# A change to a kernel

A Trainium2 kernel in raw Bass. Each change is traced through the code before it is run; then its result is given, and at the end why.

## The inputs

From the reference program:

~~~python
D_MODEL = 1024
BATCH = 1
SEQ = 256
DEPTH = 2
HEAD_DIM = 64
Q_BLOCK = 128
ROPE_THETA = 10000.0
NORM_EPS = 1e-6
NEG_INF = -1e30
MACARON_WEIGHT = 0.5
FFN_DIM = 2816
MEM_LEN = 256
XA_HEADS = 4
XA_HEAD_DIM = D_MODEL // XA_HEADS
MLA_HEADS = 4
MLA_Q_LORA = 192
MLA_KV_LORA = 128
MLA_NOPE_DIM = 64
MLA_ROPE_DIM = 32
MLA_V_DIM = 64
NSA_HEADS = 4
NSA_CMP_LEN = 32
NSA_CMP_STRIDE = 16
NSA_CMP_HIDDEN = 256
NSA_SEL_LEN = 64
NSA_SEL_BLOCKS = 8
NSA_SEL_Q_BLOCK = 64
NSA_WINDOW = 256
NSA_FORCE_SCORE = 1e4
FOX_HEADS = 4
S5_WIDTH = 256
S5_GROUP = 16
S5_GROUPS = S5_WIDTH // S5_GROUP
S5_STATE = 64
S5_DT_MIN = 1e-3
S5_DT_MAX = 1e-1
N_MIXERS = 4
GROUP_WIDTH = 256
MIX_WIDTH = N_MIXERS * GROUP_WIDTH
MLA_IN = MLA_Q_LORA + MLA_KV_LORA + MLA_ROPE_DIM
NSA_IN = NSA_HEADS * HEAD_DIM + 6 * HEAD_DIM + 3 * NSA_HEADS
FOX_IN = 3 * FOX_HEADS * HEAD_DIM + FOX_HEADS
S5_IN = S5_WIDTH
IN_WIDTH = MLA_IN + NSA_IN + FOX_IN + S5_IN
~~~

The reference program's inputs, by name, type and shape:

~~~text
x: float32 [1, 256, 1024]
mem: float32 [1, 256, 1024]
ffn1_pre_g: float32 [2, 1024]
ffn1_w_gate: float32 [2, 1024, 2816]
ffn1_w_up: float32 [2, 1024, 2816]
ffn1_w_down: float32 [2, 2816, 1024]
ffn1_post_g: float32 [2, 1024]
mix_pre_g: float32 [2, 1024]
mix_w_in: float32 [2, 1024, 2032]
mla_q_norm_g: float32 [2, 192]
mla_w_uq: float32 [2, 192, 384]
mla_kv_norm_g: float32 [2, 128]
mla_w_ukv: float32 [2, 128, 512]
nsa_cmp_pos: float32 [2, 2, 32, 64]
nsa_phi_w1: float32 [2, 2, 2048, 256]
nsa_phi_b1: float32 [2, 2, 256]
nsa_phi_w2: float32 [2, 2, 256, 64]
nsa_gate_b: float32 [2, 12]
fox_f_b: float32 [2, 4]
s5_lambda_re: float32 [2, 16, 64]
s5_lambda_im: float32 [2, 16, 64]
s5_log_dt: float32 [2, 16]
s5_b_re: float32 [2, 16, 64, 16]
s5_b_im: float32 [2, 16, 64, 16]
s5_c_re: float32 [2, 16, 16, 64]
s5_c_im: float32 [2, 16, 16, 64]
s5_d: float32 [2, 16, 16]
s5_glu_w: float32 [2, 256, 256]
s5_glu_b: float32 [2, 256]
mix_group_g: float32 [2, 4, 256]
mix_w_out: float32 [2, 1024, 1024]
mix_post_g: float32 [2, 1024]
xa_pre_g: float32 [2, 1024]
xa_mem_g: float32 [2, 1024]
xa_w_q: float32 [2, 1024, 1024]
xa_w_kv: float32 [2, 1024, 2048]
xa_w_o: float32 [2, 1024, 1024]
xa_post_g: float32 [2, 1024]
ffn2_pre_g: float32 [2, 1024]
ffn2_w_gate: float32 [2, 1024, 2816]
ffn2_w_up: float32 [2, 1024, 2816]
ffn2_w_down: float32 [2, 2816, 1024]
ffn2_post_g: float32 [2, 1024]
~~~

## The kernel

This version passes the check below. Parts that the changes do not touch are left out, as marked.

~~~python
from contextlib import ExitStack
import numpy as np
import concourse.bass as bass
from concourse import mybir
F32 = mybir.dt.float32
F32R = mybir.dt.float32r
ALU = mybir.AluOpType
ACT = mybir.ActivationFunctionType
AX = mybir.AxisListType
DEPTH, S, D, F = 2, 256, 1024, 2816
P = 128
TT = S // P
KT = D // P
UC = 256
UNIT = KT * UC
FU = F // UC
# ... lines 17 to 22 left out
G5, C5, ST5 = 16, 16, 64
PAIRS = G5 // 2
C2 = 2 * C5
CH = 4
NCH = S // CH
# ... lines 28 to 30 left out
I_CQ, I_CKV, I_KPE, I_NQ = 0, 192, 320, 352
I_KC, I_VC, I_KSL, I_VSL, I_KW, I_VW, I_G = 608, 672, 736, 800, 864, 928, 992
I_FQ, I_FK, I_FV, I_FF, I_S5, I_END = 1004, 1260, 1516, 1772, 1776, 2032
# ... lines 34 to 41 stand in the diff
M_O = M_Q + 4
N_MID = M_O + 4
SLOTS = 3
N_UNITS = 2 * 3 * FU + N_MID
FFN_AT = (0, 3 * FU + N_MID)
def slot_of(u, l):
    return (u + l * N_UNITS) % SLOTS, u // SLOTS, sum(v - 3 * FU not in PHI_UNITS for v in range(u % SLOTS, u, SLOTS))
SLOT_USES = [len(range(s, N_UNITS, SLOTS)) for s in range(SLOTS)]
SPLITS = [sum(v - 3 * FU not in PHI_UNITS for v in range(s, N_UNITS, SLOTS)) for s in range(SLOTS)]
_at = 0
def _cols(n):
    global _at
    _at += n
    return _at - n
C_FFN1, C_MIX, C_XA, C_MEM, C_FFN2, C_GRP = (_cols(KT) for _ in range(6))
C_GLUB, C_PHIB, C_QN, C_KVN = _cols(2), _cols(4), _cols(2), _cols(1)
C_LR, C_LI, C_LDT = (_cols(PAIRS) for _ in range(3))
C_POS, C_GB, C_FB = _cols(2 * CMP_KT), _cols(3 * H), _cols(H)
# ... lines 60 to 66 stand in the diff
K_CNEG, K_C01 = _cols(TT * NC_CMP), _cols(TT * NC_CMP)
K_NCC, K_NSS, K_MCC, K_MSS = _cols(TT * HD), _cols(TT * HD), _cols(TT * MLA_R), _cols(TT * MLA_R)
K_MJ, K_MQ, K_HALF, K_FOLD = _cols(CH + 1), _cols(NCH), _cols(3), _cols(NC_CMP)
# ... lines 70 to 97 left out
def program(nc, x, memory, weights, cols, mats, post, consts, out, mem_scratch):
    ctx = ExitStack()
    with ctx:
# ... lines 101 to 113 left out
        pmat = sb("pmat", NMAT)
# ... lines 115 to 124 left out
        zone = sb("zone", 8192)
        rope_t = sb("rope_t", 1024)
        st = sb("st", 160)
        small = sb("small", 576)
        PS = ctx.enter_context(nc.psum_tensor("PS", [P, 8 * 512], F32))
        def bank(b, n=1):
            return PS[:, b * 512:(b + n) * 512]
        def v3(ap_, how_, **kw):
            return ap_.rearrange(how_, **kw)
        ident = con[:, K_ID:K_ID + P]
# ... lines 135 to 161 left out
        s_b4 = [v3(zone[:, i * 1024:(i + 1) * 1024], "p (g n) -> p g n", g=PAIRS) for i in range(2)]
        s_t0 = v3(zone[:, 2048:3072], "p (g r c) -> p g r c", g=PAIRS, r=CH)
        s_cs = [v3(zone[:, 3072 + i * 512:3584 + i * 512], "p (g q) -> p g q", g=PAIRS) for i in range(2)]
        s_c = [v3(zone[:, 4096 + i * 1280:5376 + i * 1280], "p (g j c) -> p g j c", g=PAIRS, j=CH + 1)
# ... lines 166 to 218 left out
        sem, growth = {}, {}
# ... lines 220 to 228 left out
        unit_done = [signal(f"unit_done{s}", SLOT_USES[s]) for s in range(SLOTS)]
        for name, n in dict(
# ... lines 231 to 233 left out
                gu_half=2 * FU, tanh_done=4 * FU, gate_out=4 * FU, hid_done=4 * FU, hid_t=2 * FU, hid_hi_done=2 * FU, hid_split=2 * FU,
                dt_done=1, expo_ready=1, ang_ready=1, trig_done=1, s5_c_done=1, s5_w_done=1,
                proj_done=9, proj_half=4, s5_us=1, s5_u_dve=1, s5_t=1, s5_lb_act=1, s5_lb_dve=1, s5_k=1, s5_kd=1,
# ... lines 237 to 271 left out
            def at(self, name, n):
                return sem[name], self.l * growth[name] + n + CREDIT.get(name, 0)
# ... lines 274 to 283 left out
        def ffn_unit(l, f, role, i=0):
            du, i0 = dict(first=(0, 0), second=(1, 0), a=(2, 1), b=(3, 1), down=(4, 0), last=(3 * FU - 1, 0))[role]
            s, n, ns = slot_of(FFN_AT[f] + du, l)
            return s, i + (n - i0), i + (ns - i0)
        FILL = [0, 16, 32, 40, 48, 56, 60]
# ... lines 289 to 302 left out
        def y_done(l, q):
            s, n, _ = (ffn_unit(l, 0, "last"), mid(l, M_OUT + 3), mid(l, M_O + 3), ffn_unit(l, 1, "last"))[q]
            return unit_done[s], n + 1
# ... lines 306 to 313 left out
            return vn[:, g - 1, t] if g in (1, 2) else (vm if g == 0 else vf)[:, t, hh]
        s1 = v3(bank(2, 2), "p (h s) -> p h s", h=H)
# ... lines 316 to 322 stand in the diff
        hid_f = hid_hi[:, :].bitcast(F32)
        w_f = [w[:, :].bitcast(F32) for w in w_hi]
        block = ctx.enter_context(nc.Block())
        @block.sync
        def _(sp):
# ... lines 328 to 330 left out
            for l in range(DEPTH):
                E = Engine(sp, "sp", l)
                def load(s, unit):
                    sp.dma_start(raw[s][:, :], weights[l * N_UNITS + unit]).then_inc(sem[raw_in[s]], 16)
                def ffn_loads(f):
# ... lines 336 to 339 left out
                    if l == 0 and f == 0:
                        quarter, half = UNIT // 4, UNIT // 2
                        sp.dma_start(raw[0][:, 0:quarter], weights[0][:, 0:quarter]).then_inc(s_first, 16)
                        sp.dma_start(raw[0][:, quarter:half], weights[0][:, quarter:half]).then_inc(s_second, 16)
                        sp.dma_start(raw[0][:, half:], weights[0][:, half:]).then_inc(sem[raw_in[0]], 16)
                        sp.dma_start(raw[1][:, 0:half], weights[1][:, 0:half]).then_inc(s_third, 16)
                        sp.dma_start(raw[1][:, half:], weights[1][:, half:]).then_inc(sem[raw_in[1]], 16)
# ... lines 347 to 358 left out
                for m in range(N_MID):
                    s, n, ns = mid(l, m)
                    if m - SLOTS in PHI_UNITS:
                        sp.wait_ge(*E.at(unit_done[s], n))
# ... lines 363 to 369 left out
                    sp.wait_ge(sem["h_done"], DEPTH * growth["h_done"] + CREDIT["h_done"] - 2 + t + q)
# ... lines 371 to 373 left out
        def _(pool):
# ... lines 375 to 383 left out
            half = con[:, K_HALF:K_HALF + 1]
# ... lines 385 to 412 left out
                def tt(o, a, b, op):
                    E.step(g.tensor_tensor(o, a, b, op))
# ... lines 415 to 536 left out
        def _(act):
            a = nc.scalar
            for l in range(DEPTH):
                E, N = Engine(act, "act", l), Engine(act, "act", l + 1)
                def split(s, n, ns):
                    act.wait_ge(*E.at(unit_done[s], n))
                    act.wait_ge(*E.at(raw_in[s], n * 16 + 16))
                    for c_ in (slice(0, UNIT // 2), slice(UNIT // 2, UNIT)):
                        a.activation(w_hi[s][:, c_], raw[s][:, c_], ACT.Copy).then_inc(sem[hi_done[s]], 1)
                def next_split(s):
                    act.wait_ge(*N.at(unit_done[s], 0))
                    act.wait_ge(*N.at(raw_in[s], 16))
                    for c_ in (slice(0, UNIT // 2), slice(UNIT // 2, UNIT)):
                        a.activation(w_hi[s][:, c_], raw[s][:, c_], ACT.Copy).then_inc(sem[hi_done[s]], 1)
                def split_mid(m):
                    split(*mid(l, m))
# ... lines 553 to 572 left out
                def fill_hi(p):
                    n, fi, gc = PRE[p]
                    for k in range(KT):
                        act.wait_ge(*E.at("xt_ready", XT_AT[p] + k + 1))
                        a.activation(xh3[:, k], row_tile(k), ACT.Copy, scale=pcol[:, gc + k:gc + k + 1]).then_inc(sem["x_hi_done"], 1)
                def fill_hi_of(p, t, ks):
                    n, fi, gc = PRE[p]
                    for k in ks:
                        act.wait_ge(*E.at("xt_ready", XT_AT[p] + KT * t + k + 1))
                        a.activation(xh3[:, k, t * P:(t + 1) * P], tok_tile(t, k), ACT.Copy,
                                     scale=pcol[:, gc + k:gc + k + 1]).then_inc(sem["x_hi_done"], 1)
                def tanh_of(f, i, t):
                    n = PRE[3 * f][0]
                    if t == 0:
                        act.wait_ge(*E.at("gu_half", i + (f * FU + 1)))
                    else:
                        s, n_, _ = ffn_unit(l, f, "second") if isinstance(i, int) and i == 0 else ffn_unit(l, f, "b", i)
                        act.wait_ge(*E.at(unit_done[s], n_ + 1))
# ... lines 591 to 594 left out
                def hid_to_hi(f, i, to):
                    act.wait_ge(*E.at("hid_t", i + (f * FU + 1)))
                    a.activation(to, bank(6), ACT.Copy).then_inc(sem["hid_hi_done"], 1)
                def ffn_piece(f, i, last):
# ... lines 599 to 601 left out
                    if l == 0 and f == 0 and isinstance(i, int) and i == 1:
                        act.wait_ge(b_t, 1)
                        a.activation(zone[:, 0:2048], PS[:, 0:4 * 512], ACT.Copy).then_inc(b_tc, 1)
                        act.wait_ge(b_tc, 1)
                        act.dma_start(mem_scratch, zone[:, 0:2048]).then_inc(s_memst, 16)
                    split(*ffn_unit(l, f, "last") if last else ffn_unit(l, f, "a", i + 1))
                    tanh_of(f, i, 1)
                    if not last:
                        split(*ffn_unit(l, f, "b", i + 1))
# ... lines 611 to 619 stand in the diff
                        tanh_of(f, 0, 1)
                        act.wait_ge(s_mem, 16)
# ... lines 622 to 624 left out
                    else:
                        split(*ffn_unit(l, f, "a", 1))
# ... lines 627 to 634 stand in the diff
                    hid_to_hi(f, FU - 1, x_hi[:, 0:2 * S])
                def load_gain(n):
# ... lines 637 to 639 left out
                if l == 0:
                    act.wait_ge(s_con0, 16)
                    a.activation(st[:, 0:1], ident[:, 0:1], ACT.Copy)
                    act.wait_ge(x_in[0], 32)
                    fill_hi_of(0, 0, range(1))
                    for q in range(4):
                        act.wait_ge(*((s_first, 16), (s_second, 16), E.at(raw_in[0], 16), E.at(raw_in[0], 16))[q])
                        c_ = slice(q * UNIT // 4, (q + 1) * UNIT // 4)
                        a.activation(w_hi[0][:, c_], raw[0][:, c_], ACT.Copy).then_inc(sem[hi_done[0]], 1)
                        fill_hi_of(0, 0, range(q + 1, q + 2))
                    fill_hi_of(0, 0, range(5, 6))
                    for q in range(2):
                        act.wait_ge(*((s_third, 16) if q < 1 else E.at(raw_in[1], 16)))
                        c_ = slice(q * UNIT // 2, (q + 1) * UNIT // 2)
                        a.activation(w_hi[1][:, c_], raw[1][:, c_], ACT.Copy).then_inc(sem[hi_done[1]], 1)
                    fill_hi_of(0, 0, range(6, KT))
                    h_square(0, 0)
                    a.activation(dt_, pcol[:, C_LDT:C_LDT + PAIRS], ACT.Exp).then_inc(sem["dt_done"], 1)
                else:
                    fill_hi_of(0, 0, range(6))
                    h_square(0, 0)
                    a.activation(dt_, pcol[:, C_LDT:C_LDT + PAIRS], ACT.Exp).then_inc(sem["dt_done"], 1)
                    fill_hi_of(0, 0, range(6, KT))
                ffn_first(0)
                if l == 0:
                    act.dma_start(pmat[:, :], mats[0]).then_inc(s_pmat, 16)
# ... lines 666 to 670 left out
                a.activation(magj, laj, ACT.Exp)
                act.wait_ge(*E.at("ang_ready", 1))
                E.step(a.activation(proj[:, 0:552], nsa_q[:, 0:552], ACT.Abs))
                quarter = con[:, K_HALF + 2:K_HALF + 3]
                a.activation(snj, nsa_q[:, 0:40], ACT.Sin)
# ... lines 676 to 681 stand in the diff
                ffn_piece(0, FU - 1, True)
                ffn_tail(0)
# ... lines 684 to 686 left out
                fill_hi_of(1, 0, range(6))
                h_square(1, 0)
                fill_hi_of(1, 0, (6, 7))
                fill_hi_of(1, 1, range(6))
                def evac(g, t):
                    if t == 0:
                        act.wait_ge(*E.at("proj_half", g + 1))
                    else:
                        s, n, _ = mid(l, 2 * g + 1 if g else 0)
                        act.wait_ge(*E.at(unit_done[s], n + 1))
                    if g == 0:
                        act.wait_ge(*E.at("rstd_done", RSTD[N_PM] + t + 1))
                    r_, at = rstd[N_PM][:, t:t + 1], 0
                    for lo, hi in IN_GROUPS[g]:
                        src = bank(t if g else (4, 1)[t])[:, at:at + hi - lo]
                        at += hi - lo
                        if lo == I_FF:
                            to = flog[:, t]
                        elif lo == I_FV:
                            to, src = vf[:, t, :, 0:HD], v3(src, "p (h d) -> p h d", h=H)
                        else:
                            to = pr3[:, t, lo:hi]
                        i = a.activation(to, src, ACT.Copy, scale=r_)
                    i.then_inc(sem["proj_done"], 1)
                evac(0, 0)
                fill_hi_of(1, 1, (6, 7))
                h_square(1, 1)
                load_gain(1)
                split_mid(2)
                act.wait_ge(*E.at("s5_us", 1))
# ... lines 717 to 739 stand in the diff
                evac(1, 1)
                act.wait_ge(*E.at("proj_done", 5))
# ... lines 742 to 748 left out
                evac(2, 0)
# ... lines 750 to 753 left out
                a.activation(ckv_t, bank(7)[:, 0:S], ACT.Copy, scale=pcol[:, C_KVN:C_KVN + 1]).then_inc(sem["mla_t1c"], 1)
# ... lines 755 to 761 left out
                a.activation(vm[:, :, :, 0:HD], kvp[:, :, :, HD:2 * HD], ACT.Copy).then_inc(sem["mla_nope"], 1)
# ... lines 763 to 765 left out
                a.activation(s_tmp[0], bank(4), ACT.Copy).then_inc(sem["s5_yc"], 1)
                act.wait_ge(s_memst, 16)
                act.dma_start(zone[:, 2048:4096], mem_scratch).then_inc(sem["mem_in"], 16)
                act.wait_ge(*E.at("s5_ga", 1))
                a.activation(s_tmp[2], s_tmp[1], ACT.Tanh, scale=GELU_S).then_inc(sem["s5_th"], 1)
                evac(3, 0)
                act.wait_ge(*E.at("mla_t2", 1))
                a.activation(qk_a[0:MLA_D, 0:H * S], bank(2, 2)[0:MLA_D], ACT.Copy).then_inc(sem["mla_qt"], 1)
# ... lines 774 to 782 left out
                def attention_t(g):
                    act.wait_ge(*E.at("att_t", POS[g] + 1))
                    a.activation(probs_t[:, 0:1024], bank(5, 2), ACT.Copy).then_inc(sem["att_tc_act"], 1)
                def evac_kv(q):
                    s, n, _ = mid(l, KV_UNITS[q])
                    act.wait_ge(*E.at(unit_done[s], n + 1))
                    if q == 4:
                        act.wait_ge(*E.at("x_split", FILL[FI_MEM] + KT))
# ... lines 791 to 804 left out
                def mixer_hi(ks):
                    for k in ks:
                        a.activation(xh3[:, k], group_tile(k), ACT.Copy, scale=pcol[:, C_GRP + k:C_GRP + k + 1]).then_inc(sem["x_hi_done"], 1)
# ... lines 808 to 810 left out
                                     scale=pcol[:, C_MEM + k:C_MEM + k + 1]).then_inc(sem["x_hi_done"], 1)
# ... lines 812 to 820 left out
                for half in range(2):
                    s, n, _ = mid(l, N_IN - 2 + half)
                    act.wait_ge(*E.at(unit_done[s], n + 1))
# ... lines 824 to 827 left out
                for i_ in range(2):
                    i = a.activation(s_tmp[1][:, i_ * S:(i_ + 1) * S], bank(5)[:, i_ * S:(i_ + 1) * S], ACT.Tanh,
                                     scale=0.5, bias=half_b[:, i_:i_ + 1])
                i.then_inc(sem["s5_zt"], 1)
                act.wait_ge(*E.at("gate_x", 1))
                a.activation(gates, gates, ACT.Tanh, scale=0.5).then_inc(sem["gate_th"], 1)
                attention(0)
                act.wait_ge(*E.at("fox_x", 1))
                a.activation(f_b2, f_a, ACT.Exp).then_inc(sem["fox_e"], 1)
                act.wait_ge(*E.at("fox_e", 1))
                a.activation(f_a, f_b2, ACT.Ln, bias=1.0).then_inc(sem["fox_ln"], 1)
                split_mid(10)
                evac_kv(0)
# ... lines 841 to 846 stand in the diff
                                     scale=-1.0 / SCALE[3])
                i.then_inc(sem["fox_nc"], 1)
                evac_kv(2)
                act.wait_ge(*E.at("fox_tq", 1))
                a.activation(qk_a[0:HD, 0:H * S], bank(6, 2)[0:HD], ACT.Copy).then_inc(sem["fox_qt"], 1)
                split_mid(14)
                evac_kv(3)
                attention(3)
# ... lines 855 to 867 stand in the diff
                act.wait_ge(*E.at("s5_out", 1))
                for k in range(2):
                    a.activation(s5_tiles[0][:, k], s_out[:, k], ACT.Copy).then_inc(sem["x_hi_done"], 1)
                split_mid(21)
                act.wait_ge(*E.at("phi_x", 1))
                a.activation(v3(hx2, "p (a n) -> p a n", n=NC_CMP), v3(hx2, "p (a n) -> p a n", n=NC_CMP),
                                 ACT.Tanh, scale=GELU_S).then_inc(sem["phi_th"], 1)
# ... lines 875 to 878 left out
                a.activation(vct[0:NC_CMP], bank(5)[0:NC_CMP, 64:128], ACT.Copy, scale=0.5).then_inc(sem["phi_c"], 1)
# ... lines 880 to 884 left out
                a.activation(cp, cp, ACT.Exp).then_inc(sem["cmp_e"], 1)
                attention_t(2)
                act.wait_ge(*E.at("cmp_t", 1))
                a.activation(probs_t[0:NC_CMP, 0:1024], bank(6, 2)[0:NC_CMP], ACT.Copy).then_inc(sem["cmp_tc"], 1)
# ... lines 889 to 907 left out
                def xa_out(q):
                    act.wait_ge(*E.at("xo", q + 1))
                    a.activation(work[:, q * 512:(q + 1) * 512], bank(XO_BANK[q]), ACT.Copy).then_inc(sem["xoc"], 1)
                for q in range(4):
                    m = M_Q + q
                    split_mid(m + 2)
                    s, n, _ = mid(l, m)
                    act.wait_ge(*E.at(unit_done[s], n + 1))
                    a.activation(proj[:, q * 512:(q + 1) * 512], bank(4 + q % 2), ACT.Copy).then_inc(sem["xq_done"], 1)
                    if q:
                        xa_exp(q - 1)
                def xa_hi(q):
                    act.wait_ge(*E.at("xoc", q + 1))
                    a.activation(x_hi[:, q * 512:(q + 1) * 512], work[:, q * 512:(q + 1) * 512], ACT.Copy).then_inc(sem["x_hi_done"], 1)
# ... lines 922 to 955 left out
        def _(dve):
            v = nc.vector
            for l in range(DEPTH):
                E, N = Engine(dve, "dve", l), Engine(dve, "dve", l + 1)
                def tt(o, x_, y_, op):
                    return v.tensor_tensor(o, x_, y_, op)
                def stt(o, x_, s_, y_, op0, op1):
                    return v.scalar_tensor_tensor(out=o, in0=x_, scalar=s_, in1=y_, op0=op0, op1=op1)
                def split(s, n, ns):
                    for q in range(2):
                        c_ = slice(q * UNIT // 2, (q + 1) * UNIT // 2)
                        dve.wait_ge(*E.at(hi_done[s], ns * 2 + q + 1))
                        last = tt(w_lo[s][:, c_], raw[s][:, c_], w_f[s][:, c_], ALU.subtract)
                    last.then_inc(sem[split_done[s]], 1)
# ... lines 970 to 975 left out
                def split_mid(m):
                    split(*mid(l, m))
# ... lines 978 to 985 left out
                def fill_lo(p):
                    n, fi, gc = PRE[p]
                    for k in range(KT):
                        dve.wait_ge(*E.at("x_hi_done", FILL[fi] + k + 1))
                        stt(xl3[:, k], row_tile(k), pcol[:, gc + k:gc + k + 1], x_f[:, k],
                                ALU.mult, ALU.subtract).then_inc(sem["x_split"], 1)
                def fill_lo_of(at, p, t, ks):
                    n, fi, gc = PRE[p]
                    c_ = slice(t * P, (t + 1) * P)
                    for k in ks:
                        dve.wait_ge(*at("x_hi_done", FILL[fi] + KT * t + k + 1))
                        stt(xl3[:, k, c_], tok_tile(t, k), pcol[:, gc + k:gc + k + 1], x_f[:, k, c_],
                                ALU.mult, ALU.subtract).then_inc(sem["x_split"], 1)
# ... lines 999 to 1002 left out
                def h_update(q, t, j):
# ... lines 1004 to 1006 left out
                    stt(h3[:, t, c_], w3[:, t, c_], rstd[n][:, t:t + 1], h3[:, t, c_],
                        ALU.mult, ALU.add).then_inc(sem["h_done"], 1)
# ... lines 1009 to 1029 left out
                def gate_of(f, i, t):
                    at = (2 * f * FU + t) + i * 2
                    dve.wait_ge(*E.at("tanh_done", at + 1))
                    stt(f_g[:, t], f_th[:, t], 1.0, bank(4 + t)[:, 0:UC], ALU.add, ALU.mult).then_inc(sem["gate_out"], 1)
# ... lines 1034 to 1041 left out
                def ffn_piece(f, i, last):
                    split(*ffn_unit(l, f, "down", i - 1))
                    gate_of(f, i, 0)
                    hid_to_lo(f, i - 1, hid_lo[:, :], hid_f)
                    split(*ffn_unit(l, f, "last") if last else ffn_unit(l, f, "a", i + 1))
                    gate_of(f, i, 1)
                    if not last:
# ... lines 1049 to 1056 stand in the diff
                    if l == 0 and f == 0:
                        dve.wait_ge(b_ss, 1)
                        v.tensor_scalar(ss[N_QM], ss[N_QM], 1.0 / D, EPS, ALU.mult, ALU.add).then_inc(b_var, 1)
# ... lines 1060 to 1064 left out
                if l == 0:
                    fill_lo_of(E.at, 0, 0, range(1))
# ... lines 1067 to 1086 left out
                fill_lo_of(E.at, 1, 1, range(KT))
                split_mid(2)
                s, n, _ = mid(l, 1)
                dve.wait_ge(*E.at(unit_done[s], n + 1))
# ... lines 1091 to 1115 stand in the diff
                tt(s_tmp[0], bank(4), cs, ALU.mult)
                tt(s_tmp[1], bank(5), sn, ALU.mult)
                tt(s_tmp[2], bank(5), cs, ALU.mult)
                E.step(tt(s_tmp[3], bank(4), sn, ALU.mult))
                split_mid(5)
                tt(s_tmp[0], s_tmp[0], s_tmp[1], ALU.add)
                E.step(tt(s_tmp[2], s_tmp[2], s_tmp[3], ALU.subtract))
                v.tensor_tensor_scan(s_tmp[1], kc2[:, :], s_tmp[0], 0.0, ALU.mult, ALU.add)
# ... lines 1124 to 1137 left out
                tt(s_x[1][:, :, 1:NCH + 1], tgq[0], tgq[2], ALU.add).then_inc(sem["s5_x"], 1)
                split_mid(6)
                dve.wait_ge(*E.at("proj_done", 5))
                gb = v3(pcol[:, C_GB:C_GB + 3 * H], "p (b h) -> p b h", b=3)
                tt(gates, v3(pr3[:, :, I_G:I_FQ], "p t (b h) -> p t b h", b=3), bc(gb, 1, TT), ALU.add).then_inc(sem["gate_x"], 1)
# ... lines 1143 to 1162 left out
                tt(k_tok[:, :, :, HD + R2:], bc(r2[:, :, 0, 0:R2], 2, H), bc(r1[:, :, 0, R2:], 2, H), ALU.add).then_inc(sem["mla_tok"], 1)
# ... lines 1164 to 1171 left out
                stt(s_tmp[3], s_tmp[2], 1.0, s_tmp[0], ALU.add, ALU.mult).then_inc(sem["s5_g"], 1)
# ... lines 1173 to 1196 left out
                            x_f[:, k], ALU.mult, ALU.subtract).then_inc(sem["x_split"], 1)
# ... lines 1198 to 1234 left out
                def mixer_lo(n_):
                    dve.wait_ge(*E.at("x_hi_done", FILL[FI_MO] + 2 * n_ + 2))
                    for k in MO_ORDER[2 * n_:2 * n_ + 2]:
                        stt(xl3[:, k], group_tile(k), pcol[:, C_GRP + k:C_GRP + k + 1], x_f[:, k],
                            ALU.mult, ALU.subtract).then_inc(sem["x_split"], 1)
# ... lines 1240 to 1269 left out
                v.tensor_scalar(s5_r, bank(5)[:, 264:264 + TT], 1.0 / 256, EPS, ALU.mult, ALU.add).then_inc(sem["s5_var"], 1)
# ... lines 1271 to 1277 left out
                dve.wait_ge(*E.at("proj_done", 7))
# ... lines 1279 to 1281 left out
                dve.wait_ge(*E.at("s5_var", 1))
                attention_max(3)
# ... lines 1284 to 1293 stand in the diff
                dve.wait_ge(*E.at("grp_sq", 1))
                variance([(grp(ss, 0, 3, 2), 256)])
                split_mid(20)
                group_norm(0, 0, 3, 2)
                dve.wait_ge(*E.at("x_hi_done", FILL[FI_MO] + 2))
                for k in range(2):
                    tt(s5_tiles[1][:, k], s_out[:, k], s5_tiles[0][:, k].bitcast(F32), ALU.subtract).then_inc(sem["x_split"], 1)
# ... lines 1301 to 1310 left out
                stt(hx, hx2, 1.0, hx, ALU.add, ALU.mult).then_inc(sem["phi_hid"], 1)
# ... lines 1312 to 1335 left out
                tt(mo[:, :, 1], mo[:, :, 1], v3(bank(5), "p (t h d) -> p t h d", t=TT, h=H), ALU.add).then_inc(sem["cmp_done"], 1)
# ... lines 1337 to 1360 left out
                def xa_lo(q):
                    dve.wait_ge(*E.at("x_hi_done", FILL[FI_XO] + q + 1))
                    tt(x_lo[:, q * 512:(q + 1) * 512], work[:, q * 512:(q + 1) * 512],
                           x_hi[:, q * 512:(q + 1) * 512].bitcast(F32), ALU.subtract).then_inc(sem["x_split"], 1)
# ... lines 1365 to 1404 left out
        def _(pe):
# ... lines 1406 to 1408 left out
            for l in range(DEPTH):
                E = Engine(pe, "pe", l)
                def mm(o, a_, b_, first, last):
                    return t_.matmul(o, a_, b_, start=first, stop=last)
# ... lines 1413 to 1419 left out
                def unit_feature(s, n, ns, o, fill=None):
                    pe.wait_ge(*E.at(split_done[s], ns + 1))
                    for j in range(2):
                        for k in range(KT):
                            if fill is not None and j == 0:
                                pe.wait_ge(*E.at("x_split", FILL[fill] + k + 1))
# ... lines 1426 to 1428 left out
                    i.then_inc(sem[unit_done[s]], 1)
                def unit_rows(s, ns, tiles, first, last, between=None):
# ... lines 1431 to 1454 left out
                    i.then_inc(sem[unit_done[s]], 1)
# ... lines 1456 to 1471 left out
                                i.then_inc(sem["xt_ready"], 1)
                def row_scale(p):
# ... lines 1474 to 1476 left out
                    for t in range(TT):
                        i = mm(bank(6)[:, t * P:(t + 1) * P], rstd[n][:, t:t + 1].to_broadcast([P, P]), ident, True, True)
# ... lines 1479 to 1491 stand in the diff
                            pe.wait_ge(*E.at(split_done[s], k // 2))
                        q = half * KT // 2 + k
                        if fill is not None:
                            pe.wait_ge(*E.at("x_split", FILL[fill] + KT * t + q + 1))
                        w = slice(k * 2 * UC, (k + 1) * 2 * UC)
                        i = three([((xh3[:, q, c_], xl3[:, q, c_]), (w_hi[s][:, w], w_lo[s][:, w]))], bank(4 + t),
                                  q == 0, q == KT - 1)
                    return i
                def hid_transposed(f, i):
                    pe.wait_ge(s_con, 16)
                    pe.wait_ge(*E.at("hid_done", i * 2 + (2 * f * FU + 2)))
                    for j in range(2):
                        for t in range(TT):
                            o = t_.transpose(bank(6)[:, j * S + t * P:j * S + (t + 1) * P], f_hid[:, t, j * P:(j + 1) * P], ident)
                    o.then_inc(sem["hid_t"], 1)
                def gate_up(f, i):
                    (a_, an, ans), (b_, bn, bns) = (ffn_unit(l, f, r, i) for r in ("a", "b"))
                    for t in range(TT):
                        pe.wait_ge(*E.at("hid_done", i * 2 + (2 * f * FU + t - 1)))
# ... lines 1511 to 1522 stand in the diff
                        if l == 0 and p == 0:
                            pe.wait_ge(x_in[t], 32 if t == 0 else 16)
                        pe.wait_ge(s_con0, 16)
                        pe.wait_ge(*E.at("h_done", 3 * p - 2 + (1 + k // 4 if t else 0)))
                        t_.transpose(tok_tile(t, k), h3[:, t, k * P:(k + 1) * P], ident).then_inc(sem["xt_ready"], 1)
                def gate_up_first(f):
                    p, fill = 3 * f, (FI_F1, FI_F2)[f]
                    a_, b_ = ffn_unit(l, f, "first"), ffn_unit(l, f, "second")
                    keep_clock(7, 2)
                    rows_of(p, 0, range(6))
# ... lines 1533 to 1543 stand in the diff
                    pe.wait_ge(*E.at("hid_split", i + (f * FU + 1)))
                    between = (lambda: hid_transposed(f, FU - 1)) if not last and isinstance(i, int) and i == FU - 2 else None
                    unit_rows(s, ns, last_hid_tiles if last else hid_tiles, first, last, between)
                def mem_transposed():
                    pe.wait_ge(b_xn, 2)
                    mem_t = v3(PS[:, 0:4 * 512], "p (k s) -> p k s", k=KT)
                    for k in range(KT):
                        for t in range(TT):
                            i = t_.transpose(mem_t[:, k, t * P:(t + 1) * P], mem3[:, t, k * P:(k + 1) * P], ident)
                    i.then_inc(b_t, 1)
# ... lines 1554 to 1567 left out
                def first_rows_half(t, ks):
                    s, _, ns = mid(l, 0)
                    pe.wait_ge(*E.at(split_done[s], ns + 1))
                    for k in ks:
                        pe.wait_ge(*E.at("x_split", FILL[FI_MIX] + KT * t + k + 1))
# ... lines 1573 to 1577 left out
                def group_half(g, t, half):
                    s, _, ns = mid(l, 2 * g + half)
                    w = sum(b - a_ for a_, b in IN_GROUPS[g])
                    if half == 0 and 2 * g + t > 2:
                        pe.wait_ge(*E.at("proj_done", 2 * g + t))
# ... lines 1583 to 1587 left out
                    if t == 1:
                        i.then_inc(sem[unit_done[s]], 1)
# ... lines 1590 to 1602 left out
                for j in range(2):
                    for k in range(KT):
                        if j == 0:
                            if k == KT // 2:
                                rows_of(1, 1, (6, 7))
                            pe.wait_ge(*E.at("x_split", FILL[FI_MIX] + KT + k + 1))
                        i = three([((w_hi[s][:, k * UC + j * P:k * UC + (j + 1) * P],
                                     w_lo[s][:, k * UC + j * P:k * UC + (j + 1) * P]), (xh3[:, k], xl3[:, k]))],
                                  bank(5)[:, j * S:(j + 1) * S], k == 0, k == KT - 1)
                i.then_inc(sem[unit_done[s]], 1)
# ... lines 1613 to 1627 stand in the diff
                        i = t_.transpose(bank(4 + 2 * q + g // 4)[:, (g % 4) * P:(g % 4 + 1) * P],
                                         s_w[q][:, g].rearrange("p j c -> p (j c)"), ident)
# ... lines 1630 to 1633 left out
                for q in range(2):
                    for g in range(PAIRS):
                        i = mm(bank(4 + q)[:, g * NCH:(g + 1) * NCH], s_lb[:, q, g], s_u[:, g], True, True)
# ... lines 1637 to 1699 left out
                def phi_unit(q):
                    s, n, _ = mid(l, PHI_UNITS[q])
                    j, half = q // 2, q % 2
# ... lines 1703 to 1737 left out
                def out_rows(q, t, js):
                    s, _, ns = mid(l, M_OUT + q)
# ... lines 1740 to 1907 left out
                s, _, ns = mid(l, M_OUT + 3)
# ... lines 1909 to 1967 left out
def pack(inputs):
# ... lines 1969 to 1977 left out
        at = l * N_UNITS
# ... lines 1979 to 2024 left out
    for l in range(DEPTH):
# ... lines 2026 to 2044 left out
        for q in range(G5):
            pair, e = q // 2, q % 2
            rows, at = slice(e * ST5, (e + 1) * ST5), pair * C2 + e * C5
            m[rows, W_BR + at:W_BR + at + C5] = g["s5_b_re"][l, q]
# ... lines 2049 to 2057 stand in the diff
            "mats": mats, "post": post, "consts": constants()}
def kernel(**inputs):
    import concourse.bacc as bacc
# ... lines 2061 to 2069 left out
~~~

## The check

Each version is built for the chip and then run in the instruction-level simulator with its race detector on. The run must end, and the outputs must be finite and agree with the reference within bounds. A version can fail by a data race, a semaphore race, a deadlock, NaN or inf, wrong values, a read of memory that it has not written, or a refusal by the build. The simulator fills memory that was never written with NaN and refuses most reads of bytes that still belong to an earlier tile. The race detector takes semaphore waits and drains, with what follows from them, as order. Queue order serves between TensorE's matmuls and transposes, except in the row-tile case below; on another engine it does not order a compute instruction's write after an earlier compute instruction's read, whatever the distance. It also counts as data races, when nothing orders them, two engines on one PSUM bank and 32-partition quadrant, reads included; two matmuls from different row tiles of one tiling mode into one bank and quadrant; and two Pool instructions in which different Q7 cores both read or both write the same 16 partitions, the cores being counted from each operand's start partition. A wait on an engine's compute instruction covers its earlier compute instructions. Most reads of SBUF or PSUM bytes last written under another tensor's name are refused, padding included.

## Change 1, to the kernel above

~~~diff
--- before.py
+++ after.py
@@ -34,8 +34,8 @@
 IN_GROUPS = [[(I_KC, I_KW)], [(I_CQ, I_NQ), (I_KW, I_FQ), (I_FF, I_S5)], [(I_NQ, I_KC), (I_FQ, I_FK)],
              [(I_FK, I_FV), (I_FV, I_FF)]]
 N_IN = 2 * len(IN_GROUPS)
-PHI_UNITS = [N_IN + i for i in (3, 5, 8, 10)]
-KV_UNITS = [N_IN + i for i in (0, 1, 2, 4, 6, 7, 9, 11)]
+PHI_UNITS = [N_IN + i for i in (3, 5, 9, 11)]
+KV_UNITS = [N_IN + i for i in (0, 1, 2, 4, 6, 7, 8, 10)]
 KV_BANK = [0] + 7 * [1]
 M_OUT = N_IN + 12
 M_Q = M_OUT + 4
@@ -60,7 +60,7 @@
 NCOL = _at
 _at = 0
 W_UQ, W_UKV, W_GLU, W_PHI2 = _cols(2 * H * MLA_D), _cols(H * 128), _cols(2 * 256), _cols(4 * HD)
-W_BR, W_BI, W_CR, W_CI, W_D = (_cols(PAIRS * C2) for _ in range(5))
+W_BR, W_BI, W_CR, W_CI, W_D = (_cols(n * C2) for n in 4 * [PAIRS] + [2])
 NMAT = _at
 _at = 0
 K_ID, K_ONE, K_TRI, K_MASK = (_cols(P) for _ in range(4))
@@ -316,7 +316,8 @@
         s0 = v3(bank(4), "p (h s) -> p h s", h=H)
         def o_of(g, t):
             return v3(bank((2 if g != 2 else 5) if t else 4)[:, 0:H * 65], "p (h d) -> p h d", h=H)
-        k_ps = v3(bank(2, 2), "p (g n) -> p g n", g=PAIRS)
+        k_ps = v3(bank(2)[:, 0:2 * P], "p (i n) -> p i n", i=2)
+        k_sum = v3(zone[:, 7696:7696 + 2 * P], "p (i n) -> p i n", i=2)
         c_ps = v3(bank(5)[:, 128:256], "p (a n) -> p a n", n=16)
         XT_BANK, XO_BANK = (2, 3, 2, 4), (0, 1, 5, 6)
         x_f = v3(x_hi[:, :].bitcast(F32), "p (k s) -> p k s", k=KT)
@@ -611,9 +612,9 @@
                 def ffn_first(f):
                     if l == 0 and f == 0:
                         fill_hi_of(3 * f, 1, range(6))
+                        fill_hi_of(3 * f, 1, (6, 7))
                         split(*ffn_unit(l, f, "a", 1))
                         tanh_of(f, 0, 0)
-                        fill_hi_of(3 * f, 1, (6, 7))
                         h_square(3 * f, 1)
                         load_gain(3 * f)
                         split(*ffn_unit(l, f, "b", 1))
@@ -627,8 +628,8 @@
                         fill_hi_of(3 * f, 1, range(6))
                         h_square(3 * f, 1)
                         load_gain(3 * f)
+                        fill_hi_of(3 * f, 1, (6, 7))
                         tanh_of(f, 0, 0)
-                        fill_hi_of(3 * f, 1, (6, 7))
                         split(*ffn_unit(l, f, "b", 1))
                         tanh_of(f, 0, 1)
                 def ffn_tail(f):
@@ -676,6 +677,7 @@
                 a.activation(csj, proj[:, 0:40], ACT.Sin, scale=-1.0, bias=quarter)
                 a.activation(zone[:, 3072:3584], proj[:, 40:552], ACT.Sin, scale=-1.0, bias=quarter)
                 a.activation(zone[:, 3584:4096], nsa_q[:, 40:552], ACT.Sin).then_inc(sem["trig_done"], 1)
+                a.activation(st[:, 0:1], ident[:, 0:1], ACT.Tanh)
                 with act.Fori(FU // 2, FU - 1) as i:
                     ffn_piece(0, i, False)
                     act.wait_ge(s_con, 16)
@@ -717,23 +719,23 @@
                 act.wait_ge(*E.at("s5_w_done", 1))
                 u_ps = v3(bank(5), "p (i q r) -> p i q r", i=2, r=CH)
                 u_to = v3(s_u.rearrange("p g q -> p (g q)"), "p (i a q) -> p a i q", i=2, a=4)
-                for j in range(2):
-                    for q in range(4):
+                for q in range(2):
+                    for j in range(CH):
                         i = a.activation(u_to[32 * j:32 * j + 32, q], u_ps[32 * q:32 * q + 32, :, :, CH - 1 - j],
                                          ACT.Copy)
                 i.then_inc(sem["proj_done"], 1)
+                split_mid(3)
+                evac(0, 1)
                 split_mid(4)
-                evac(0, 1)
-                split_mid(3)
                 act.wait_ge(*E.at("s5_t", 1))
                 act.wait_ge(*E.at("s5_k", 1))
                 a.activation(zone[:, 0:1024], bank(4, 2),
                                  ACT.Copy).then_inc(sem["s5_lb_act"], 1)
                 act.wait_ge(*E.at("s5_kd", 1))
                 for j in (2, 3):
-                    i = a.activation(s_t0[32 * j:32 * j + 32, :, CH - 1 - j:CH, :],
-                                     v3(bank(2, 2), "p (g r c) -> p g r c", g=PAIRS, r=CH)
-                                     [32 * j:32 * j + 32, :, 0:j + 1, :], ACT.Copy)
+                    for q in range(4):
+                        i = a.activation(s_t0[32 * j:32 * j + 32, q::4, CH - 1 - j:CH, :],
+                                         v3(k_sum[32 * q:32 * q + 32], "p i (r c) -> p i r c", r=CH)[:, :, 0:j + 1, :], ACT.Copy)
                 i.then_inc(sem["s5_t0_act"], 1)
                 evac(1, 0)
                 split_mid(5)
@@ -841,6 +843,7 @@
                 attention_t(0)
                 evac_kv(1)
                 split_mid(12)
+                a.activation(st[:, 0:1], ident[:, 0:1], ACT.Exp)
                 act.wait_ge(*E.at("fox_cum", 1))
                 for hh in range(H):
                     i = a.activation(ka[HD:HD + 1, hh], bank(5)[32 * hh:32 * hh + 1, 0:S], ACT.Copy,
@@ -855,13 +858,13 @@
                 split_mid(15)
                 attention_t(3)
                 evac_kv(4)
-                split_mid(17)
+                split_mid(16)
                 act.wait_ge(*E.at("nsa_t", 2))
                 a.activation(nsa_q[0:HD, :], bank(6, 2)[0:HD], ACT.Copy).then_inc(sem["nsa_tc_act"], 1)
                 evac_kv(5)
                 attention(1)
+                split_mid(18)
                 attention_t(1)
-                split_mid(19)
                 evac_kv(6)
                 group_squares((0, 2), "att_out", 2)
                 split_mid(20)
@@ -1049,8 +1052,12 @@
                         split(*ffn_unit(l, f, "b", i + 1))
                 def ffn_first(f):
                     fill_lo_of(E.at, 3 * f, 1, range(6))
-                    split(*ffn_unit(l, f, "a", 1))
-                    fill_lo_of(E.at, 3 * f, 1, (6, 7))
+                    if l == 0 and f == 0:
+                        fill_lo_of(E.at, 3 * f, 1, (6, 7))
+                        split(*ffn_unit(l, f, "a", 1))
+                    else:
+                        split(*ffn_unit(l, f, "a", 1))
+                        fill_lo_of(E.at, 3 * f, 1, (6, 7))
                     gate_of(f, 0, 0)
                     split(*ffn_unit(l, f, "b", 1))
                     gate_of(f, 0, 1)
@@ -1091,25 +1098,26 @@
                 keep_row_scale()
                 u_in = v3(bank(5), "p (i s) -> p i s", i=2)
                 tt(u_in, u_in, row_r2, ALU.mult).then_inc(sem["s5_us"], 1)
-                dve.wait_ge(*E.at("proj_done", 2))
+                dve.wait_ge(*E.at("s5_us", 1))
                 u_ps = v3(bank(5), "p (i q r) -> p i q r", i=2, r=CH)
                 u_to = v3(s_u.rearrange("p g q -> p (g q)"), "p (i a q) -> p a i q", i=2, a=4)
-                for j in (2, 3):
-                    for q in range(4):
+                for q in (2, 3):
+                    for j in range(CH):
                         i = v.tensor_copy(u_to[32 * j:32 * j + 32, q], u_ps[32 * q:32 * q + 32, :, :, CH - 1 - j])
                 i.then_inc(sem["s5_u_dve"], 1)
                 dve.wait_ge(*E.at("s5_k", 1))
-                tt(k_ps[:, :, 0:C2], k_ps[:, :, 0:C2], v3(pmat[:, W_D:W_D + PAIRS * C2], "p (g c) -> p g c",
-                                                                g=PAIRS), ALU.add).then_inc(sem["s5_kd"], 1)
+                v.tensor_copy(k_sum[:, :, C2:], k_ps[:, :, C2:])
+                tt(k_sum[:, :, 0:C2], k_ps[:, :, 0:C2], v3(pmat[:, W_D:W_D + 2 * C2], "p (i c) -> p i c", i=2),
+                   ALU.add).then_inc(sem["s5_kd"], 1)
+                split_mid(3)
                 split_mid(4)
-                split_mid(3)
                 dve.wait_ge(*E.at("s5_t", 1))
                 v.tensor_copy(zone[:, 1024:2048], bank(6, 2)).then_inc(sem["s5_lb_dve"], 1)
                 dve.wait_ge(*E.at("s5_kd", 1))
                 for j in (0, 1):
-                    i = v.tensor_copy(s_t0[32 * j:32 * j + 32, :, CH - 1 - j:CH, :],
-                                      v3(bank(2, 2), "p (g r c) -> p g r c", g=PAIRS, r=CH)
-                                      [32 * j:32 * j + 32, :, 0:j + 1, :])
+                    for q in range(4):
+                        i = v.tensor_copy(s_t0[32 * j:32 * j + 32, q::4, CH - 1 - j:CH, :],
+                                          v3(k_sum[32 * q:32 * q + 32], "p i (r c) -> p i r c", r=CH)[:, :, 0:j + 1, :])
                 i.then_inc(sem["s5_t0_dve"], 1)
                 sn, cs = zone[:, 3584:4096], zone[:, 3072:3584]
                 dve.wait_ge(*E.at("s5_v", 1))
@@ -1284,10 +1292,10 @@
                 split_mid(15)
                 attention_copy(3)
                 attention_out(3)
-                split_mid(17)
+                split_mid(16)
                 attention_max(1)
+                split_mid(18)
                 attention_copy(1)
-                split_mid(19)
                 s, n, _ = mid(l, PHI_UNITS[3])
                 dve.wait_ge(*E.at(unit_done[s], n + 1))
                 v.tensor_copy(phi_rows, bank(0)).then_inc(sem["phi_h"], 1)
@@ -1479,13 +1487,15 @@
                     i.then_inc(sem["row_scale"], 1)
                 last_hid_tiles = [(xh3[:, j], xl3[:, j]) for j in range(2)]
                 hid_tiles = [(hid_hi[:, j * S:(j + 1) * S], hid_lo[:, j * S:(j + 1) * S]) for j in range(2)]
-                def gate_up_tile(f, unit, half, t, fill=None):
+                def gate_up_tile(f, unit, half, t, fill=None, between=None):
                     s, _, ns = unit
                     c_ = slice(t * P, (t + 1) * P)
                     by_piece = fill == FI_F1 and l == 0 and t == 0
                     if not by_piece:
                         pe.wait_ge(*E.at(split_done[s], ns + 1))
                     for k in range(KT // 2):
+                        if between and k == KT // 4:
+                            between()
                         if by_piece and half == 0:
                             pe.wait_ge(*E.at(split_done[s], k - 2))
                         elif by_piece and k % 2 == 0:
@@ -1511,12 +1521,12 @@
                         o = gate_up_tile(f, (a_, an, ans), 0, t)
                         if t == 1:
                             o.then_inc(sem[unit_done[a_]], 1)
+                            if l == 0 and f == 0 and isinstance(i, int) and i == 1:
+                                mem_transposed()
                         o = gate_up_tile(f, (b_, bn, bns), 1, t)
                         if t == 0:
                             o.then_inc(sem["gu_half"], 1)
                             hid_transposed(f, i - 1)
-                            if l == 0 and f == 0 and isinstance(i, int) and i == 1:
-                                mem_transposed()
                     o.then_inc(sem[unit_done[b_]], 1)
                 def rows_of(p, t, ks):
                     for k in ks:
@@ -1533,11 +1543,9 @@
                     pe.wait_ge(*E.at("hid_done", 2 * f * FU - 1))
                     gate_up_tile(f, a_, 0, 0, fill)
                     rows_of(p, 0, range(6, KT))
-                    gate_up_tile(f, b_, 1, 0, fill).then_inc(sem["gu_half"], 1)
-                    rows_of(p, 1, range(6))
+                    gate_up_tile(f, b_, 1, 0, fill, lambda: rows_of(p, 1, range(6))).then_inc(sem["gu_half"], 1)
                     pe.wait_ge(*E.at("hid_done", 2 * f * FU))
-                    gate_up_tile(f, a_, 0, 1, fill).then_inc(sem[unit_done[a_[0]]], 1)
-                    rows_of(p, 1, range(6, KT))
+                    gate_up_tile(f, a_, 0, 1, fill, lambda: rows_of(p, 1, range(6, KT))).then_inc(sem[unit_done[a_[0]]], 1)
                     gate_up_tile(f, b_, 1, 1, fill).then_inc(sem[unit_done[b_[0]]], 1)
                 def ffn_down(f, i, first, last):
                     s, _, ns = ffn_unit(l, f, "last") if last else ffn_unit(l, f, "down", i)
@@ -1613,15 +1621,17 @@
                 row_scale(1)
                 pe.wait_ge(*E.at("s5_w_done", 1))
                 pe.wait_ge(*E.at("s5_c_done", 1))
-                for g in range(PAIRS):
+                for i_ in range(2):
                     for q in range(2):
-                        i = mm(k_ps[:, g, :], s_b4[q][:, g], s_c[q][:, g, 0:CH], q == 0, q == 1)
+                        for g in range(4 * i_, 4 * i_ + 4):
+                            i = mm(k_ps[g % 4 * C2:(g % 4 + 1) * C2, i_], s_b4[q][:, g, 0:C2], s_c[q][:, g, 0:CH], q == 0, q == 1)
                 i.then_inc(sem["s5_k"], 1)
                 s, _, _ = mid(l, 0)
                 first_rows_half(1, range(KT)).then_inc(sem[unit_done[s]], 1)
                 pe.wait_ge(s_con, 16)
                 pe.wait_ge(*E.at("row_scale_kept", 1))
                 pe.wait_ge(s_con, 16)
+                pe.wait_ge(*E.at("proj_done", 2))
                 pe.wait_ge(*E.at("s5_u_dve", 1))
                 for q in range(2):
                     for g in range(PAIRS):
@@ -2049,9 +2059,8 @@
             m[rows, W_BI + at:W_BI + at + C5] = g["s5_b_im"][l, q]
             m[rows, W_CR + at:W_CR + at + C5] = g["s5_c_re"][l, q].T
             m[rows, W_CI + at:W_CI + at + C5] = g["s5_c_im"][l, q].T
-            for j in range(CH):
-                for i in range(C5):
-                    m[j * C2 + e * C5 + i, W_D + at + i] = g["s5_d"][l, q, i]
+            for i in range(C5):
+                m[pair % 4 * C2 + e * C5 + i, W_D + pair // 4 * C2 + e * C5 + i] = g["s5_d"][l, q, i]
         for n, name in enumerate(("ffn1_post_g", "mix_post_g", "xa_post_g", "ffn2_post_g")):
             post[l * 4 + n] = g[name][l]
     return {"x": g["x"].reshape(S, D), "mem": g["mem"].reshape(S, D), "weights": w, "cols": cols,
~~~

### Trace

1. The hunks in order.
 - PHI_UNITS becomes 11, 13, 17, 19; KV_UNITS ends 16, 18.
 - W_D shrinks to two column blocks.
 - k_ps moves into bank 2, columns 0:256; k_sum is new at zone 7696:7952.
 - ACT ffn_first: the t=1 fills of k=6,7 move ahead of tanh_of(f, 0, 0), and at l=0 f=0 ahead of a split.
 - Dummy Tanh and Exp write st[:, 0:1].
 - ACT u copy: quadrants q 0,1, all j. Splits 3/4 are reordered. The s_t0 copy reads k_sum.
 - ACT and DVE: splits 17/19 become 16/18.
 - DVE ffn_first: reordered at l=0 f=0 only.
 - DVE u copy: q 2,3, waiting on s5_us instead of proj_done 2; k_sum is built.
 - PE: gate_up_tile gains `between`; mem_transposed moves; gate_up_first uses `between`.
 - PE: the k matmuls become 32-partition outputs, and a proj_done 2 wait is added.
 - pack: the W_D layout changes.

2. Units. Is a slot miscounted? By u mod 3, units 16, 17, 18, 19 sit in slots 1, 2, 0, 1 at l=0. SPLITS and slot_of compute from PHI_UNITS. Split 16 waits for unit 13, split 18 for unit 15 (evac_kv(5) precedes it on ACT), split 20 for unit 17. If PE keeps phi2, kv6, phi3, kv7, it runs units 17, 16, 19, 18, and 16 still precedes 19 in slot 1. The load of 19 needs split 16, which both engines issue early. No cycle shows; the PE order is in left-out lines.

3. K product. For i_=0, q=0, g=0..3 write quadrants 0..3 with start, and q=1 then accumulates. i_=1 starts next in columns 128:256. Its start clears the bits of each bank and quadrant, not the data, as the Trainium skill's PSUM page says, and the i_=0 groups are finished by then. Contraction is over all 128 partitions, so all use one row tile. The output is 32 x 128 and the moving operand 4 x 32 = 128. Legal.

4. Values of k. The old W_D repeated the same block for every j, and the old s_t0 copy read partition block j of k, so all four blocks had to hold the same K. The new K of pair g sits at partitions 32*(g%4), column block g//4. pack writes `m[pair % 4 * C2 + e * C5 + i, W_D + pair // 4 * C2 + e * C5 + i]`, the same place. The s_t0 copy with `q::4` takes g = q and q+4 from k_sum[32q:32q+32], i = 0, 1. This agrees.

5. k_sum ordering. The DVE copy and the add precede the s5_kd increment; ACT and DVE both wait on s5_kd. The add takes one PSUM and one SBUF input. s_c ends at zone 6656; other users of 7696:7952 are in left-out lines.

6. u copy. ACT reads bank 5 quadrants 0,1 while DVE reads 2,3; different quadrants may be accessed together. They write different q entries of s_u. PE now waits for proj_done 2 as well as s5_u_dve before transposing into bank 5. DVE no longer inherits ACT's `s5_w_done` wait through `proj_done` 2. Whether s_u overlaps bytes used before s5_w_done is in left-out lines, so this stays open.

7. ACT now needs xt_ready for t=1 k=6,7 before tanh_of(f, 0, 0). Does PE reach those rows without that tanh? PE waits for hid_done 2*f*FU, which belongs to earlier work, and x_split of t=1 k=0,1, which come from range(6). No deadlock.

8. rows_of in gate_up_first. Its waits are x_in, s_con0 and h_done; none is on readers of the PSUM tiles. Each transpose increments xt_ready, and ACT reads tile k as soon as it is ready while PE goes on to k+1. DVE then reads the same tile in fill_lo_of. So within one call over range(6), the six tiles must lie in six different banks, or PE would write a bank being read. A full 128x128 tile covers every quadrant.

9. Old reuse. rows_of(p, 1, range(6)) followed the whole of gate b at t=0, whose last wait is x_split for t=0, q=7. So all eight t=0 tiles had been read by ACT and DVE before any t=1 tile was written.

10. New reuse, by hand. `gate_up_tile(f, b_, 1, 0, fill, lambda: rows_of(p, 1, range(6)))` has half=1 and t=0.
 - k=0: q=4, wait x_split FILL+5.
 - k=1: q=5, wait FILL+6.
 - k=2: `if between and k == KT // 4: between()` fires before that trip's waits.
 Only t=0 tiles 0..5 are known to be read. Tiles 6 and 7 were transposed just before, by `rows_of(p, 0, range(6, KT))`, and their fill_hi and fill_lo reads may still be running.

11. Can the t=1 tiles avoid the banks of t=0 tiles 6 and 7? Bank 4 is being accumulated by this gate tile (`bank(4 + t)`, 512 columns, q=0 to 7), so seven banks remain. Tiles 6 and 7 need two different banks, by the argument of step 8, and the t=1 tiles need six: eight in all. At least one of the six must land in a bank of tile 6 or 7, whatever tok_tile's left-out mapping is.

12. Does another wait close it? At l=0 f=0 the h_done count is -2 plus 1 or 2 plus a credit, about the residual rows and not these reads. x_in[1] is a load. by_piece's split_done wait at k=0 of half 1 asks only for an early piece; ACT issues both halves of w_hi[1] before `fill_hi_of(0, 0, range(6, KT))`. In the other phases split_done for the unit is awaited before k=0. Whether DVE puts fill_lo of 6,7 ahead of that split is in left-out lines, but ACT's printed order puts w_hi[1] first. Nothing printed orders the reads.

13. The second use, rows_of(p, 1, range(6, KT)) at k=2 of gate a at t=1, has seen t=1 tiles 0 and 1 read. It previously had 0..3. If 6 and 7 reuse the banks of 0 and 1, this one is safe.

14. mem_transposed writes banks 0..3 between gate a t=1 and gate b t=1 at i=1; its b_xn wait is kept. ACT's b_t read sits in ffn_piece and still follows it. The down accumulation in these banks is in left-out lines.

15. Weighing. The strongest finding is step 11: PE writes a t=1 transpose into a PSUM bank from which ACT or DVE may still read t=0 tile 6 or 7, with no wait between. It is met in the first FFN, ahead of the possible s_u overlap of step 6. The phi/kv reorder and the new K layout hold. The forecast is a data race by PSUM bank conflict; the remaining doubt is a left-out DVE order.

Verdict before the run: it fails with a data race (chance of passing: 27 in 100).

### Result

The version failed with a data race.

~~~text
PsumBankConflict: PSUM bank conflict (core 0): PE WRITE(PS) and the earlier Activation READ(PS) both use PSUM bank 6, partitions 0-31, and nothing orders them: the earlier instruction is Activation instruction #15 and engine PE is only synchronized with Activation instructions through #12.
Prior Instruction I-1136 : ACT Activation wait:S[xt_ready]>=8 out=[dt.float32r@x_hi_set+1792:[[2048, 128], [1, 128]]] in=[dt.float32@PS_set+3072:[[4096, 128], [1, 128]], 0, dt.float32@pcol_set+7:[[129, 128], [1, 1]], 0] func=ActivationFunctionType.Copy  update:S[x_hi_done]++1
Current Instruction I-4401 :  PE Matmult wait:S[h_done]>=3 out=[dt.float32@PS_set+3072:[[4096, 128], [1, 128]]] in=[dt.float32@con_set:[[1043, 128], [1, 128]], dt.float32@h_set+1664:[[2048, 128], [1, 128]]] start_tensor_calc=True stop_tensor_calc=True is_transpose=True tile_size=(128, 128) tile_position=(0, 0)  update:S[xt_ready]++1
~~~

## Trying a fix

Steps 10 and 11 found it. PE's transpose from `h_set+1664` is tile (1, 5). Activation #15, `xt_ready` >= 8, reads tile (0, 7), also in bank 6. PE has followed Activation only through #12. `between()` needs an `x_split` wait first; step 13's call lost a similar guard.

~~~diff
--- before.py
+++ after.py
@@ -1496,4 +1496,5 @@
                     for k in range(KT // 2):
                         if between and k == KT // 4:
+                            pe.wait_ge(*E.at("x_split", FILL[fill] + KT * t + (half + 1) * KT // 2))
                             between()
                         if by_piece and half == 0:
~~~

Before the first `between()` the wait asks for FILL + 8, so DVE, and through `x_hi_done` ACT, has read all t=0 tiles. Before the second it asks for FILL + 12, the four t=1 tiles that the old order covered. The trip k=3 waited for the same counts, and no new tile feeds them, so a deadlock is unlikely. A hidden fault may remain in the moved u copies, `k_sum` or the unit order, whose users are partly left out. Chance of passing: 66 in 100.

The patched version passed the check.

The pass confirms the wait before the first call: it cures the fault the check reported, though the patched version was not run on a chip. The same line also delays the second call to FILL + 12. No run showed a fault there, and its need rests on `tok_tile`'s left-out bank map, so that order may be more than needed. Both calls stay at k=2, each now behind its wait.

## Why change 1 failed

PE may overwrite a PSUM tile that ACT or DVE reads only after a wait that follows its last reader; `rows_of` has none on the readers of the earlier row tiles, so here its place must supply it. Before the change gate b's last trip, waiting for FILL+8, stood ahead of the call. On a chip, where the two accesses overlap, the Trainium skill's PSUM page measures a collision error and wrong reads for such a pair; PE could also replace a tile before it is read.

The trace in hindsight. Steps 10 and 11 decided it, and they hold: a count of covered tiles against free banks was enough without the bank map, and the message then supplied the bank. Step 12's early-piece reading fits PE being synchronized through #12, the first half of `w_hi[1]`.

The doubts of steps 2, 5, 6 and 14 rested on left-out lines. The patched version keeps that code and passes, so none of them fails this check; for a chip the pass settles nothing. In step 13's case the patched version adds a wait.

To carry over. When PSUM writes are moved into the middle of a matmul loop whose per-trip waits had ordered them after another engine's reads, recount which reads the trips before the new call have covered, bank by bank.
